# A change to a kernel

A Trainium2 kernel in raw Bass. Each change is traced through the code before it is run; then its result is given, and at the end why.

## The inputs

From the reference program:

~~~python
D_MODEL = 1024
BATCH = 1
SEQ = 1024
DEPTH = 1
DEC_BATCH = 8
DEC_SEQ = 1
PAST_LEN = 4096
PAGE_SIZE = 128
RET_HEADS = 4
RET_DK = 128
RET_DV = 256
FOX_HEADS = 8
FOX_HD = 64
RET_QK_W = RET_HEADS * RET_DK
RET_V_W = RET_HEADS * RET_DV
FOX_W = FOX_HEADS * FOX_HD
D_FF = 2816
CONV_W = 3
CHUNK = 128
Q_BLOCK = 128
ROPE_BASE = 10000.0
LN_EPS = 1e-5
GN_EPS = 1e-5
ALPHA = (2 * DEPTH) ** 0.25
BETA = (8 * DEPTH) ** -0.25
IN_SPLITS = (RET_QK_W, RET_QK_W, RET_V_W, RET_V_W, FOX_W, FOX_W, FOX_W, FOX_HEADS, D_MODEL, D_MODEL)
IN_COLS = sum(IN_SPLITS)
kernel_name = 'hybrid_retention_fox_convffn_step'
~~~

The reference program's inputs, by name, type and shape:

~~~text
x_prompt: float32 [1, 1024, 1024]
x_sample: float32 [8, 1, 1024]
cache_k: float32 [1, 320, 128, 8, 64]
cache_v: float32 [1, 320, 128, 8, 64]
cache_logf: float32 [1, 320, 128, 8]
state_ret: float32 [1, 8, 4, 128, 256]
state_conv: float32 [1, 8, 2, 2816]
page_table: int32 [8, 32]
w_in: float32 [1, 1024, 6664]
b_f: float32 [1, 8]
ret_gn_w: float32 [1, 1024]
ret_gn_b: float32 [1, 1024]
w_pa: float32 [1, 1024, 1024]
w_pb: float32 [1, 512, 1024]
w_o: float32 [1, 1024, 1024]
ln1_w: float32 [1, 1024]
ln1_b: float32 [1, 1024]
w_up: float32 [1, 1024, 2816]
w_gate: float32 [1, 1024, 2816]
conv_w: float32 [1, 3, 2816]
conv_b: float32 [1, 2816]
w_down: float32 [1, 2816, 1024]
ln2_w: float32 [1, 1024]
ln2_b: float32 [1, 1024]
~~~

## The kernel

This version passes the check below. Parts that the changes do not touch are left out, as marked.

~~~python
from contextlib import ExitStack
import numpy as np
import concourse.bass as bass
from concourse import mybir
F32 = mybir.dt.float32
F32R = mybir.dt.float32r
BF16 = mybir.dt.bfloat16
I32 = mybir.dt.int32
ACT = mybir.ActivationFunctionType
ALU = mybir.AluOpType
AX = mybir.AxisListType
P = 128
D = 1024
SEQ = 1024
NS = 8
T = SEQ + NS
KD = D // P
NCH = 3
TC = T // NCH
RH, DK, DV = 4, 128, 256
FH, HD = 8, 64
# ... lines 22 to 28 left out
QB = SEQ // P
C_RQ, C_RK, C_RV, C_RG = 0, 512, 1024, 2048
C_FQ, C_FK, C_FV, C_FF, C_GA, C_GB = 3072, 3584, 4096, 4608, 4616, 5640
RING = 2
# ... lines 33 to 48 left out
def job(base, parity, local):
    return base + local, (parity + local) % RING
def load_weight(g, eng, jb, src, kt=KD, m=P):
    j, slot = jb
    wait_apart(eng, g.w_split, j + 1, g.mm_chunk)
    eng.dma_start(g.w_raw[slot][:, 0:kt, 0:m], src).then_inc(g.w_land[slot], 16)
def split_hi(g, act, jb, kt=KD, m=P):
    j, slot = jb
    act.wait_ge(g.w_land[slot], (j - slot) * (16 // RING) + 16)
    act.wait_ge(g.mm_chunk, NCH * (j + 1))
    act.activation(g.w_hi[slot][:, 0:kt, 0:m], g.w_raw[slot][:, 0:kt, 0:m], ACT.Copy).then_inc(g.w_rounded, 1)
def split_lo(g, dve, jb, kt=KD, m=P):
    j, slot = jb
    dve.wait_ge(g.w_rounded, j + 1)
    dve.tensor_tensor(g.w_lo[slot][:, 0:kt, 0:m], g.w_raw[slot][:, 0:kt, 0:m],
                      g.w_hi[slot][:, 0:kt, 0:m].bitcast(F32), ALU.subtract).then_inc(g.w_split, 1)
def product(g, pe, jb, xh, xl, kt=KD, m=P, before=None, ready=None, after=None):
    j, slot = jb
    pe.wait_ge(g.w_split, RING + j + 1)
    for n in range(NCH):
        pe.wait_ge(g.bank_free[n], j + 1)
        if before:
            before(n)
        for k in range(kt):
            if ready and n == 0:
                ready(k)
            for i, (w, x) in enumerate(((g.w_hi, xh), (g.w_hi, xl), (g.w_lo, xh))):
                mm = pe.matmul(g.bank[n][0:m, 0:TC], w[slot][:, k, 0:m], x[:, k, chunk(n)],
                               start=(k == 0 and i == 0), stop=(k == kt - 1 and i == 2))
        mm.then_inc(g.mm_chunk, 1)
        if after:
            after(n)
def chunk_ready(g, eng, j, n):
    eng.wait_ge(g.mm_chunk, NCH * (RING + j) + n + 1)
# ... lines 83 to 115 left out
def prepare(nc, g, a, c, o):
    with ExitStack() as ctx:
        sb = lambda n, s, d=F32: ctx.enter_context(nc.sbuf_tensor(n, s, d))
        sem = lambda n: ctx.enter_context(nc.semaphore(n))
# ... lines 120 to 139 left out
        bank = g.bank
        sums = [*bank[0:NCH], bank[4]]
        x_in = a["x_prompt"].rearrange("a (t p) d -> (a t) p d", p=P)
        with nc.Block() as block:
            @block.sync
            def _(sp):
# ... lines 146 to 161 left out
            def _(pe):
                pe.nop().then_inc(x_turned, 2 * STAGES)
                pe.nop().then_inc(g.mm_chunk, NCH * RING)
                pe.wait_ge(const_land, 16)
                def turn(q, u, rows_n):
                    for half in range(2):
                        pe.wait_ge(x_split, q * 2 + half + 1)
                        for k in range(4):
                            mm = pe.transpose(bank[2 * (u % 2) + half][:, k * P:k * P + rows_n],
                                              stage[u][0:rows_n, (4 * half + k) * P:(4 * half + k + 1) * P],
                                              g.ident[0:rows_n, 0:rows_n])
                        mm.then_inc(x_turned, 1)
# ... lines 174 to 179 left out
                for n in range(4):
# ... lines 181 to 183 left out
                    for h in range(4):
                        mm = pe.transpose(bank[4 + n][:, h * P:(h + 1) * P], view[:, 4 * hg + h, :], g.ident[:])
                    mm.then_inc(rows_turned, 1)
# ... lines 187 to 189 left out
                for f in range(FT):
                    mm = pe.transpose(bank[3][:, f * 20:(f + 1) * 20], conv_rows[:, f * P:(f + 1) * P], g.ident[0:20, 0:20])
                mm.then_inc(conv_turned, 1)
                pe.wait_ge(const_land, 64)
                for n in range(4):
# ... lines 195 to 197 left out
                    if n < NCH:
                        pe.wait_ge(g.bank_free[n], 2)
                    for h in range(4):
                        pe.matmul(sums[n][:, h * P:(h + 1) * P], later_row[:], row_t[:, s, 4 * hg + h, :], start=True, stop=False)
                        mm = pe.matmul(sums[n][:, h * P:(h + 1) * P], total_b[s][:, 4 * hg + h, :], later_page[:], start=False, stop=True)
                    mm.then_inc(bias_mm, 1)
            @block.scalar
            def _(act):
# ... lines 206 to 225 left out
                for n in range(NCH):
                    chunk_ready(g, act, 0, n)
                    act.activation(z[:, chunk(n)], bank[n][0:FH, 0:TC], ACT.Identity, bias=bf_col[:]).then_inc(g.bank_free[n], 1)
# ... lines 229 to 242 left out
            def _(dve):
                dve.memset(g.eps[:], EPS)
                dve.nop().then_inc(x_split, 4)
                dve.nop().then_inc(g.w_split, RING)
                for n in range(NCH):
                    dve.nop().then_inc(g.bank_free[n], 1)
# ... lines 249 to 261 left out
                for s in range(2):
                    dve.wait_ge(rows_land[s], 16)
                    dve.tensor_reduce(total[s][:], rows[s][:].rearrange("p (r h) -> p h r", h=FH), AX.X, ALU.add).then_inc(total_done, 1)
                for n in range(NCH):
                    dve.wait_ge(g.bank_free[n], 2)
# ... lines 267 to 272 left out
            def _(pool):
# ... lines 274 to 280 left out
def fox(nc, g, a, c, o):
    with ExitStack() as ctx:
        sb = lambda n, s, d=F32: ctx.enter_context(nc.sbuf_tensor(n, s, d))
        sem = lambda n: ctx.enter_context(nc.semaphore(n))
# ... lines 285 to 298 left out
        bank = g.bank
# ... lines 300 to 318 left out
        with nc.Block() as block:
            @block.gpsimd
            def _(pool):
# ... lines 322 to 330 left out
            def _(sp):
# ... lines 332 to 345 left out
            def _(pe):
                with pe.Fori(0, NIT) as it:
                    for u in range(2):
# ... lines 349 to 352 left out
                        for n in range(NCH):
                            pe.wait_ge(g.bank_free[n], it * 6 + 3 * u + 5)
                        for t in range(QB + 1):
# ... lines 356 to 360 left out
                            mm = pe.transpose(b[0:n, P:2 * P], vT[:, t * P:t * P + n], g.ident[:])
                            if t == QB:
                                mm = pe.transpose(b[0:n, 2 * P:3 * P], q_new_t[:], g.ident[:])
                            mm.then_inc(turned, 1)
# ... lines 365 to 368 left out
                        def qk(s):
                            i, r = s // 2, s % 2
                            pe.wait_ge(expd, pair * STEPS + s + 1)
                            for piece in range(0, i + 1, 4):
                                n = min(4, i + 1 - piece)
                                out = bank[3 + 2 * (s % 2) + piece // 4]
                                last = piece + n == i + 1
                                pe.matmul(out[:, 0:n * P], q1[:, r, i * P:(i + 1) * P], k1[:, r, piece * P:(piece + n) * P],
                                          start=True, stop=False, skip_group_check=True)
                                mm = pe.matmul(out[:, 0:n * P], q2[:, r, i * P:(i + 1) * P], k2[:, r, piece * P:(piece + n) * P],
                                               start=False, stop=not last, skip_group_check=True)
                                if last:
                                    mm = pe.matmul(out[:, (n - 1) * P:n * P], ident_b[:], causal[:],
                                                   start=False, stop=True, skip_group_check=True)
                            mm.then_inc(logits, 1)
                        def turn_prob(s):
                            i = s // 2
                            pe.wait_ge(expd, pair * STEPS + s + 3)
                            for part in range(1 if i < 4 else 2):
                                done = pair * STEPS + s if part == 0 else pair * len(LONG) + LONG.index(s)
                                pe.wait_ge(pt_out[part], done + 1)
                                for n, blk in enumerate(range(4 * part, min(i + 1, 4 * part + 4))):
                                    mm = pe.transpose(bank[part][:, n * P:(n + 1) * P], prob[s % 2][:, blk * P:(blk + 1) * P], g.ident[:])
                                mm.then_inc(pt[part], 1)
                        def values(s):
# ... lines 394 to 398 left out
                            for blk in range(i + 1):
                                mm = pe.matmul(bank[2][:, 0:HD], prob_t[s % 2][:, blk, :], kv[u][:, blk, 1, r * HD:(r + 1) * HD],
                                               start=(blk == 0), stop=(blk == i))
                            mm.then_inc(pv, 1)
# ... lines 403 to 419 left out
                for t in range(QB + 1):
                    n = P if t < QB else NS
                    mm = pe.transpose(bank[3][0:n, t * FH:(t + 1) * FH], g.lf[:, t * P:t * P + n], g.ident[0:FH, 0:FH])
                mm.then_inc(lf_turned, 1)
            @block.scalar
            def _(act):
# ... lines 426 to 428 left out
                with act.Fori(0, NIT) as it:
                    for u in range(2):
                        pair = it * 2 + u
                        j0 = it * 6 + 1 + 3 * u
# ... lines 433 to 483 left out
            def _(dve):
# ... lines 485 to 501 left out
                with dve.Fori(0, NIT) as it:
                    for u in range(2):
                        pair = it * 2 + u
                        j0 = it * 6 + 1 + 3 * u
                        for w in range(3):
# ... lines 507 to 514 left out
                            for n in range(NCH):
# ... lines 516 to 525 left out
                                ins.then_inc(g.bank_free[n], 1)
                        for n in range(NCH):
                            chunk_ready(g, dve, j0 + 2, n)
                            dve.tensor_copy(vT[:, chunk(n)], bank[n][:, 0:TC]).then_inc(g.bank_free[n], 1)
# ... lines 530 to 556 left out
GRP = 2
NG = NPG // GRP
SLOTS = 4
# ... lines 560 to 569 left out
def retain(nc, g, a, c, o):
    with ExitStack() as ctx:
        sb = lambda n, s, d=F32: ctx.enter_context(nc.sbuf_tensor(n, s, d))
        sem = lambda n: ctx.enter_context(nc.semaphore(n))
# ... lines 574 to 604 left out
        bank = g.bank
# ... lines 606 to 632 left out
        with nc.Block() as block:
            @block.sync
            def _(sp):
# ... lines 636 to 649 left out
                def load_group(ring, land, used, cache, n, q, slot, ids):
                    sp.wait_ge(used, n * NG + q * SLOTS + slot + 1)
                    for p in range(GRP):
                        page = cache[ds(ids[slot * GRP + p], 1)].rearrange("n r h e -> (n r) (h e)")
                        sp.dma_start(ring[slot][:, p, :], page).then_inc(land[slot], 16)
# ... lines 655 to 683 left out
                for j in range(FH // 2):
                    sp.dma_start(g.fo_dram[j, :, SEQ:T], fos[:, j, :]).then_inc(fos_stored, 16)
                sp.wait_ge(fos_stored, 16 * (FH // 2))
            @block.gpsimd
            def _(pool):
                def all_max(n):
                    wait_apart(pool, maxed, n + 1, g.mm_chunk)
# ... lines 691 to 725 left out
            def _(pe):
                def cache_values(n, u, i, first):
                    slot = i % SLOTS
# ... lines 729 to 731 left out
                    pe.wait_ge(v_land[slot], n * (NG // SLOTS * GRP * 16) + (i // SLOTS + 1) * GRP * 16)
                    for p in range(GRP):
                        for j in range(4):
                            mm = pe.matmul(bank[7][32 * j:32 * j + 2, 0:P], score[u][:, i * GRP + p, 2 * j:2 * j + 2],
                                           vals[slot][:, p, j * P:(j + 1) * P], start=(first and p == 0), stop=False)
                    mm.then_inc(v_used, 1)
                def cache_tail(n, u):
# ... lines 739 to 742 left out
                    for j in range(4):
                        mm = pe.matmul(bank[7][32 * j:32 * j + 2, P:P + 1], psum_p[u][:, 2 * j:2 * j + 2],
                                       ones_col[:], start=True, stop=True)
                    mm.then_inc(pv, 1)
# ... lines 747 to 753 left out
                def body(h, last):
# ... lines 755 to 767 left out
                    for n in range(NCH):
                        pe.wait_ge(g.bank_free[n], h * NJ + J0 + 9)
                    pe.wait_ge(rot, h * 6 + 6)
                    for t in range(NB):
# ... lines 772 to 776 left out
                        for e in range(2):
                            mm = pe.transpose(b[0:n, (1 + e) * P:(2 + e) * P], rvT[:, e, t * P:t * P + n], g.ident[:])
                        mm.then_inc(rows_t, 1)
# ... lines 780 to 782 left out
                    def out(t):
# ... lines 784 to 789 left out
                        mm = pe.matmul(b[:, 0:DV], inner[:, t, :], vrows[:, t, :], start=True, stop=(t == 0))
                        if t:
                            mm = pe.matmul(b[:, 0:DV], qd[:, t, :], state[t % 3][:], start=False, stop=True)
                        mm.then_inc(o_mm, 1)
# ... lines 794 to 817 left out
                    for b_ in range(NS):
                        pe.wait_ge(s_new, h * NS + b_ + 1)
                        mm = pe.matmul(bank[3][0:NS, 0:DV], qmask[:, b_, :], st_s[:, b_, :], start=(b_ == 0), stop=(b_ == NS - 1))
                    mm.then_inc(o_mm, 1)
                    values_b(1)
                    product(g, pe, job(h * NJ + J0, 1, 8), g.xh, g.xl, after=lambda n: values_b(2 + n))
                    for t in range(NB):
# ... lines 825 to 827 left out
                        if t >= 2:
                            wait_apart(pe, rn_out, h * 2 * NB + 2 * t - 2, g.w_split)
                        for e in range(2):
                            mm = pe.transpose(b[:, e * P:e * P + n], vrows[0:n, t, e * P:(e + 1) * P], g.ident[0:n, 0:n])
                        mm.then_inc(rn_t, 1)
                        if t % 3 == 2:
                            values_b(5 + t // 3)
                    if last:
                        product(g, pe, job(h * NJ + J0, 1, 9), g.xh, g.xl, after=ending)
                    else:
                        for w in range(9, NJ + 3):
                            product(g, pe, job(h * NJ + J0, 1, w), g.xh, g.xl, after=lambda n, w=w: values_b(8 + 3 * (w - 9) + n))
                        product(g, pe, job(h * NJ + J0, 1, NJ + 3), g.xh, g.xl, after=ending)
# ... lines 841 to 843 left out
            def _(act):
# ... lines 845 to 847 left out
                def gate_of(j, j0, q, tile, b):
                    split_hi(g, act, job(j0, 1, j + 1))
                    at = b * T
                    act.wait_ge(gate_stored[b], q)
                    for n in range(NCH):
                        chunk_ready(g, act, j0 + j, n)
                        act.activation(gate_rows[:, at + n * TC:at + (n + 1) * TC], bank[n][:, 0:TC], ACT.Sigmoid).then_inc(g.bank_free[n], 1)
                    for n in range(NCH):
                        act.wait_ge(g.bank_free[n], j0 + (j + 2))
                    act.dma_start(g.gate_dram[ds(tile, 1)].rearrange("a p t -> (a p) t"), gate_rows[:, at:at + T]).then_inc(gate_stored[b], 16)
                for b in range(2):
                    act.nop().then_inc(gate_stored[b], 1)
                split_hi(g, act, job(J0, 1, 1))
                split_hi(g, act, job(J0, 1, 2))
# ... lines 862 to 864 left out
                def body(h, last):
                    nxt = lambda w: split_hi(g, act, job(h * NJ + J0, 1, w + 1))
                    for b in range(2):
                        gate_of(4 + b, h * NJ + J0, h * 32 + 17, h * 2 + (KD + b), b)
                    for w in (6, 7):
                        nxt(w)
                        for n in range(NCH):
                            chunk_ready(g, act, h * NJ + J0 + w, n)
                            if w == 6 and n == 0:
                                act.wait_ge(g_stored, h * 32)
                            act.activation(rvT[:, w - 6, chunk(n)], bank[n][:, 0:TC], ACT.Copy).then_inc(g.bank_free[n], 1)
# ... lines 876 to 908 left out
                    for w in (8, 9):
                        if w == 9:
                            nxt(9)
                        for n in range(NCH):
                            k = 3 * (w - 8) + n
                            chunk_ready(g, act, h * NJ + J0 + w, n)
                            act.wait_ge(gated, h * 6 + max(0, k - 1))
                            act.activation(sg[k % 2][:], bank[n][:, 0:TC], ACT.Silu).then_inc(g.bank_free[n], 1)
                        act.wait_ge(gated, h * 6 + 3 * (w - 7))
                        act.dma_start(g.g_dram[ds(h * 2 + (w - 8), 1)].rearrange("a p t -> (a p) t"), rvT[:, w - 8, :]).then_inc(g_stored, 16)
                    if not last:
# ... lines 920 to 931 left out
            def _(dve):
                def cache_logits(n, u, i):
                    if i < NG:
                        slot = i % SLOTS
                        if i == 0:
                            dve.wait_ge(qb_land[u], wide_count(n, u))
                        dve.wait_ge(k_land[slot], n * (NG // SLOTS * GRP * 16) + (i // SLOTS + 1) * GRP * 16)
                        dve.tensor_tensor(keys[slot][:], keys[slot][:], qb[u][:].unsqueeze(1).to_broadcast([P, GRP, FH * HD]), ALU.mult).then_inc(k_mult, 1)
                    if i >= 1:
                        slot = (i - 1) % SLOTS
                        dve.wait_ge(k_mult, n * NG + i)
                        dve.tensor_reduce(score[u][:, (i - 1) * GRP:i * GRP, :],
                                          keys[slot][:].rearrange("p g (h e) -> p g h e", e=HD), AX.X, ALU.add).then_inc(k_used, 1)
                def wide_count(n, u):
                    return (n - u) * 8 + 16
                def cache_max(n, u):
# ... lines 948 to 950 left out
                    dve.tensor_reduce(score[u][0:NS, NPG, :], new_prod[:].rearrange("p (h e) -> p h e", e=HD), AX.X, ALU.add).then_inc(biased, 1)
                    dve.wait_ge(biased, n * 2 + 1)
                    dve.wait_ge(k_used, (n + 1) * NG + SLOTS)
                    dve.tensor_tensor(score[u][:], score[u][:], g.dec_bias[:, ds(n, 1)].rearrange("p a s h -> p (a s) h"), ALU.add).then_inc(biased, 1)
# ... lines 955 to 959 left out
                def cache_sum(n, u):
                    dve.wait_ge(prob, n + 1)
                    dve.tensor_reduce(psum_p[u][:], score[u][:].rearrange("p s h -> p h s"), AX.X, ALU.add).then_inc(summed, 1)
# ... lines 963 to 975 left out
                split_lo(g, dve, job(J0, 1, 1))
# ... lines 977 to 987 left out
                def rotate(j, r0, w, n):
                    dst, scale, k, b = (rqT, rkT)[w], (1.0, DK ** -0.5)[w], 3 * w + n, bank[n]
                    chunk_ready(g, dve, j, n)
# ... lines 991 to 995 left out
                    ins.then_inc(g.bank_free[n], 1)
                    dve.wait_ge(g.bank_free[n], j + 2)
                    dve.tensor_tensor(dst[:, chunk(n)], t1[:], t2[:], ALU.add).then_inc(rot, 1)
                for w in range(3):
                    if w:
                        split_lo(g, dve, job(J0, 1, w + 1))
# ... lines 1002 to 1007 left out
                split_lo(g, dve, job(J0, 1, 4))
                cache_shift(0, 0)
                def body(h, last):
# ... lines 1011 to 1013 left out
                    def keys_b(e):
                        if not last:
                            for i in take(KEYS_B, e):
                                cache_logits(h * 2 + 2, 0, i)
                    nxt = lambda w: split_lo(g, dve, job(h * NJ + J0, 1, w + 1))
# ... lines 1019 to 1026 left out
                    for t in range(QB):
# ... lines 1028 to 1033 left out
                        else:
# ... lines 1035 to 1037 left out
                            dve.scalar_tensor_tensor(state[(t + 1) % 3][:], state[t % 3][:], hc[:, CDEC], b[:, P:P + DV], ALU.mult, ALU.add).then_inc(st_new, 1)
# ... lines 1039 to 1048 left out
                    dve.tensor_tensor(qmask[:], rqT[:, SEQ:T].unsqueeze(1).to_broadcast([P, NS, NS]), own_col[:], ALU.mult).then_inc(masks, 1)
                    dve.wait_ge(s_land, h * 16 + 16)
                    for b_ in range(NS):
                        dve.wait_ge(kv_s, h * NS + b_ + 1)
                        dve.scalar_tensor_tensor(st_s[:, b_, :], st_s[:, b_, :], hc[:, RDEC], bank[4 + b_ % 2][:, 0:DV], ALU.mult, ALU.add).then_inc(s_new, 1)
                    nxt(8)
                    keys_b(0)
                    for t in range(NB):
# ... lines 1057 to 1060 left out
                        wait_apart(dve, stat, h * NB + t + 1, g.mm_chunk)
# ... lines 1062 to 1065 left out
                    dve.tensor_scalar(mv[:, :, 1], mv[:, :, 1], EPS, None, ALU.add).then_inc(rstd_part, 1)
# ... lines 1067 to 1074 left out
                    for w in (8, 9):
                        if w == 9:
                            nxt(9)
                        for n in range(NCH):
                            k = 3 * (w - 8) + n
                            dve.wait_ge(g.bank_free[n], h * NJ + J0 + w + 2)
# ... lines 1081 to 1083 left out
                    if not last:
# ... lines 1085 to 1098 left out
                        cache_norm(h * 2 + 1)
                        cache_out(h * 2 + 1)
                heads(dve, body)
def tile_of(w, f, k0=0, kt=KD):
    return w.rearrange("a (k p) c -> p (a k) c", p=P)[:, k0:k0 + kt, ds(f * P, P)]
def finish(nc, g, a, c, o):
    JA = 13 + 10 * RH
    JB = JA + KD
    JO = JB + KD
    JF = JO + KD
    NT = QB + 1
    assert (NT + 2) * D <= 2 * KD * T
    KB = FH // 2
    LANDS = 4
    FIRST_RAW = 4
    sections, f0, j0 = [], 0, JF
# ... lines 1115 to 1122 stand in the diff
        at = nc.sbuf_base
        acc = sb("acc", [P, KD, T])
        mh = nc.alloc_sbuf_tensor_at("merged_hi", [P, KD, T], F32R, offset=at)
        at = nc.sbuf_base
        gh, gl = sb("moving_hi", [P, KD, T], F32R), sb("moving_lo", [P, KD, T], F32R)
        z = nc.alloc_sbuf_tensor_at("z", [P, KD, T], F32, offset=at)
        g_raw = nc.alloc_sbuf_tensor_at("gated_raw", [P, KD, T], F32, offset=at + KD * T * 4)
        raw = [g_raw[:, n, :] for n in range(KD)] + [z[:, KB + n, :] for n in range(KB)]
        y = [nc.alloc_sbuf_tensor_at(f"y{i}", [P, D], F32, offset=g.x_at + i * D * 4) for i in range(NT)]
        wide = [nc.alloc_sbuf_tensor_at(f"ln2_wide{i}", [P, D], F32, offset=g.x_at + (NT + i) * D * 4) for i in range(2)]
        stage = [sb(f"stage{i}", [P, T + 2]) for i in range(2)]
        gate = [sb(f"gate{i}", [P, T]) for i in range(2)]
        tmp = sb("chunk_tmp", [P, TC])
        ln_cols = sb("ln1_cols", [P, 2, KD])
        over = sb("one_over_width", [P, P])
        zsum, rstd = stage[0], stage[1]
# ... lines 1139 to 1143 left out
        bank = g.bank
        gate_land = [sem("gate_land0"), sem("gate_land1")]
        s_land, s_hi, s_lo, ln_land = [sem(f"raw_land{i}") for i in range(LANDS)], sem("stage_hi"), sem("stage_lo"), sem("ln_land")
# ... lines 1147 to 1150 left out
        fc_done, c1, conv, gelu, a_hi, a_lo = (sem(n) for n in ("fc_done", "conv_first", "conv_step", "gelu", "a_hi", "a_lo"))
# ... lines 1152 to 1156 left out
        mv2 = [sb(f"ln2_mean_var{i}", [P, 4]) for i in range(2)]
        with nc.Block() as block:
            @block.sync
            def _(sp):
                def load_gate(i):
                    if i >= 2:
                        for n in range(NCH):
                            sp.wait_ge(g.bank_free[n], JA + i)
# ... lines 1165 to 1173 left out
                sp.wait_ge(g.mm_chunk, NCH * (RING + JB))
# ... lines 1175 to 1178 left out
                for w, name in enumerate(("ln1_w", "ln1_b")):
                    sp.dma_start(ln_cols[:, w, :], a[name].rearrange("a (k p) -> p (a k)", p=P), allow_slow_non_contiguous=True).then_inc(ln_land, 16)
                sp.dma_start(o[11][:, :, 0, :], a["state_conv"][:, :, 1, :]).then_inc(y_stored, 16)
                with sp.Fori(0, FT) as f:
# ... lines 1183 to 1185 left out
                sp.wait_ge(g.mm_chunk, NCH * (RING + sections[-1][3]))
                for w, name in enumerate(("ln2_w", "ln2_b")):
                    sp.dma_start(wide[w][:], a[name].to_broadcast([P, D])).then_inc(ln_land, 16)
                for t in range(NT):
# ... lines 1190 to 1194 left out
                sp.wait_ge(y_stored, 16 * (NT + 1))
                sp.wait_ge(cr_stored, 32 * FT)
            @block.gpsimd
            def _(pool):
                pool.memset(over[:], 1.0 / D).then_inc(over_set, 1)
                with pool.Fori(0, KD // 2 - 1) as it:
                    for u in (1, 2):
                        load_weight(g, pool, job(it * 2 + JA, JA % 2, u), tile_of(a["w_pa"], it * 2 + u))
                load_weight(g, pool, job(JA + KD - 2, JA % 2, 1), tile_of(a["w_pa"], KD - 1))
                with pool.Fori(0, KD // 2) as it:
                    for u in range(2):
                        load_weight(g, pool, job(it * 2 + JB, JB % 2, u), tile_of(a["w_pb"], it * 2 + u, 0, KB), KB)
                with pool.Fori(0, KD // 2) as it:
                    for u in range(2):
                        load_weight(g, pool, job(it * 2 + JO, JO % 2, u), tile_of(a["w_o"], it * 2 + u))
                def up_and_gate(i, f0, ju):
                    for u, w in enumerate((a["w_up"], a["w_gate"])):
                        load_weight(g, pool, job(i * 2 + ju, ju % 2, u), tile_of(w, i + f0))
                for s, (f0, n, ju, jd) in enumerate(sections):
                    if s == 0:
                        up_and_gate(0, f0, ju)
                        for k in range(NCH):
                            pool.wait_ge(normed, (k + 1) * KD)
                            for t in range(KD):
                                ins = pool.tensor_scalar(acc[:, t, chunk(k)], z[:, t, chunk(k)], ln_cols[:, 1, t:t + 1], ALPHA, ALU.add, ALU.mult)
# ... lines 1220 to 1231 stand in the diff
                    for u in range(2):
                        product(g, pe, job(it * 2 + JA, JA % 2, u), gh, gl, ready=lambda k: pe.wait_ge(s_lo, k + 1))
                with pe.Fori(0, KD // 2) as it:
                    for u in range(2):
                        product(g, pe, job(it * 2 + JB, JB % 2, u), gh[:, 0:KB, :], gh[:, KB:2 * KB, :], KB,
                                ready=lambda k: pe.wait_ge(s_lo, KD + k + 1))
                pe.wait_ge(over_set, 1)
                of_m = dict(ready=lambda k: pe.wait_ge(m_lo, NCH * k + 1),
                            before=lambda n: pe.wait_ge(m_lo, NCH * (KD - 1) + n + 1) if n else None)
                def mean_of(n):
                    pe.wait_ge(z_summed, NCH * (KD - 1) + n + 1)
                    pe.matmul(bank[3 + n][:, 0:TC], over[:], zsum[:, chunk(n)], start=True, stop=True).then_inc(mean, 1)
                def var_of(n):
                    if n == 2:
                        pe.wait_ge(root, 1)
                    for k in range(KD):
                        pe.wait_ge(squared, n * KD + k + 1)
                        pe.matmul(bank[6 + n % 2][:, 0:TC], over[:], square(n * KD + k), start=(k == 0), stop=(k == KD - 1)).then_inc(var, 1)
                with pe.Fori(0, KD // 2 - 1) as it:
                    for u in range(2):
                        product(g, pe, job(it * 2 + JO, JO % 2, u), mh, gl, **of_m)
                product(g, pe, job(JO + KD - 2, JO % 2, 0), mh, gl, **of_m)
                product(g, pe, job(JO + KD - 2, JO % 2, 1), mh, gl, **of_m, after=lambda n: mean_of(n - 1) if n else None)
                mean_of(2)
                var_of(0)
                var_of(1)
                var_of(2)
                for f0, n, ju, jd in sections:
                    with pe.Fori(0, n) as i:
                        product(g, pe, job(i * 2 + ju, ju % 2, 0), g.xh, g.xl, before=lambda k: pe.wait_ge(h_lo, (k + 1) * KD))
# ... lines 1262 to 1279 stand in the diff
                    act.wait_ge(s_land[n % LANDS], 16 * (n // LANDS + 1))
                    act.activation(gh[:, n % KD, :], raw[n], ACT.Copy).then_inc(s_hi, 1)
                for n in range(KD):
                    if n == FIRST_RAW:
                        split_hi(g, act, job(JA, JA % 2, 1))
                    raw_hi(n)
                with act.Fori(0, KD // 2 - 1) as it:
                    for u in (2, 3):
                        split_hi(g, act, job(it * 2 + JA, JA % 2, u))
                split_hi(g, act, job(JB, JB % 2, 0), KB)
                for n in range(KD, KD + KB):
                    raw_hi(n)
                with act.Fori(0, KD // 2 - 1) as it:
                    for u in (1, 2):
                        split_hi(g, act, job(it * 2 + JB, JB % 2, u), KB)
                split_hi(g, act, job(JB + KD - 2, JB % 2, 1), KB)
                split_hi(g, act, job(JO, JO % 2, 0))
                with act.Fori(0, KD // 2) as it:
                    for u in range(2):
                        split_hi(g, act, job(it * 2 + JO, JO % 2, u + 1))
# ... lines 1300 to 1313 left out
                act.wait_ge(ln_land, 32)
# ... lines 1315 to 1326 left out
                for s, (f0, n, ju, jd) in enumerate(sections):
                    with act.Fori(0, n) as i:
                        f = i + f0
                        split_hi(g, act, job(i * 2 + ju, ju % 2, 1))
                        act.wait_ge(conv, f * 5)
                        act.wait_ge(cr_t, f)
                        act.activation(fc[:], g.conv_cols[:, ds(f, 1), :].rearrange("p a c -> p (a c)"), ACT.Copy).then_inc(fc_done, 1)
                        for k in range(NCH):
                            chunk_ready(g, act, i * 2 + ju, k)
                            act.activation(up[:, 2 + k * TC:2 + (k + 1) * TC], bank[k][:, 0:TC], ACT.Copy).then_inc(g.bank_free[k], 1)
                        for k in range(NCH):
                            act.wait_ge(g.bank_free[k], i * 2 + ju + 2)
                        act.wait_ge(fc_done, f + 1)
                        act.wait_ge(a_lo, f)
                        act.activation(act_in[:, 0:SEQ], up[:, 0:SEQ], ACT.Identity, scale=fc[:, 16:17], bias=fc[:, 19:20]).then_inc(c1, 1)
                        split_hi(g, act, job(i * 2 + ju, ju % 2, 2))
                        act.wait_ge(conv, f * 5 + 5)
                        act.activation(act_in[:, 0:T], act_in[:, 0:T], ACT.Gelu_apprx_tanh).then_inc(gelu, 1)
                        for k in range(NCH):
                            act.wait_ge(g.bank_free[k], i * 2 + ju + 3)
                        if s == 0:
                            act.wait_ge(h_scaled, NCH)
                        act.activation(gh[:, ds(i, 1), :].rearrange("p a t -> p (a t)"), act_in[:, 0:T], ACT.Copy).then_inc(a_hi, 1)
# ... lines 1350 to 1368 stand in the diff
                    dve.wait_ge(s_hi, n + 1)
                    dve.tensor_tensor(dst, raw[n], gh[:, n % KD, :].bitcast(F32), ALU.subtract).then_inc(s_lo, 1)
                def gated_product(it, u):
                    dve.wait_ge(gate_land[u], it * 16 + 16)
                    for n in range(NCH):
                        chunk_ready(g, dve, it * 2 + (JA + u), n)
                        dve.tensor_tensor(acc[:, ds(it * 2 + u, 1), chunk(n)].rearrange("p a t -> p (a t)"), bank[n][:, 0:TC], gate[u][:, chunk(n)], ALU.mult).then_inc(g.bank_free[n], 1)
                def merged(it, u):
                    dve.wait_ge(gate_land[u], it * 16 + (KD // 2 + 1) * 16)
                    for n in range(NCH):
                        i = (it * 2 + u) * NCH + n
                        j = it * 2 + (JB + u)
                        cols = lambda x: x[:, ds(it * 2 + u, 1), chunk(n)].rearrange("p a t -> p (a t)")
                        chunk_ready(g, dve, j, n)
                        dve.wait_ge(m_lo, i)
                        dve.tensor_tensor(tmp[:], bank[n][:, 0:TC], gate[u][:, chunk(n)], ALU.mult).then_inc(g.bank_free[n], 1)
                        dve.wait_ge(g.bank_free[n], j + 2)
                        dve.tensor_tensor(tmp[:], tmp[:], cols(acc), ALU.add).then_inc(m_sum, 1)
# ... lines 1387 to 1389 left out
                        dve.tensor_tensor(cols(gl), tmp[:], cols(mh).bitcast(F32), ALU.subtract).then_inc(m_lo, 1)
                LAST = KD // 2 - 1
                for n in range(KD):
                    if n == FIRST_RAW:
                        split_lo(g, dve, job(JA, JA % 2, 1))
                    raw_lo(n, gl[:, n, :])
                dve.memset(zsum[:], 0.0).then_inc(z_part, 1)
                with dve.Fori(0, LAST) as it:
                    for u in range(2):
                        gated_product(it, u)
                        split_lo(g, dve, job(it * 2 + JA, JA % 2, u + 2))
                gated_product(LAST, 0)
                split_lo(g, dve, job(JB, JB % 2, 0), KB)
                gated_product(LAST, 1)
                for n in range(KD, KD + KB):
                    raw_lo(n, gh[:, n - KD + KB, :])
                with dve.Fori(0, LAST) as it:
                    for u in range(2):
                        split_lo(g, dve, job(it * 2 + JB, JB % 2, u + 1), KB)
                        merged(it, u)
                split_lo(g, dve, job(JB + KD - 2, JB % 2, 1), KB)
                merged(LAST, 0)
                split_lo(g, dve, job(JO, JO % 2, 0))
# ... lines 1413 to 1416 left out
                def projected(it, u):
                    split_lo(g, dve, job(it * 2 + JO, JO % 2, u + 1))
                    for n in range(NCH):
# ... lines 1420 to 1422 left out
                        chunk_ready(g, dve, j, n)
                        dve.wait_ge(z_done, i)
                        dve.scalar_tensor_tensor(tmp[:], cols(g.xh).bitcast(F32), ALPHA, bank[n][:, 0:TC], ALU.mult, ALU.add).then_inc(g.bank_free[n], 1)
                        dve.wait_ge(g.bank_free[n], j + 2)
                        dve.scalar_tensor_tensor(cols(z), cols(g.xl).bitcast(F32), ALPHA, tmp[:], ALU.mult, ALU.add).then_inc(z_done, 1)
                        dve.wait_ge(z_done, i + 1)
                        dve.wait_ge(z_summed, i)
                        dve.tensor_tensor(zsum[:, chunk(n)], zsum[:, chunk(n)], cols(z), ALU.add).then_inc(z_summed, 1)
                with dve.Fori(0, KD // 2) as it:
                    for u in range(2):
                        projected(it, u)
                dve.wait_ge(ln_land, 32)
# ... lines 1435 to 1441 left out
                for n in range(NCH):
# ... lines 1443 to 1447 left out
                    for k in range(KD):
                        dve.wait_ge(h_hi, n * KD + k + 1)
                        dve.scalar_tensor_tensor(g.xl[:, k, chunk(n)], z[:, k, chunk(n)], ln_cols[:, 1, k:k + 1],
                                                 g.xh[:, k, chunk(n)].bitcast(F32), ALU.add, ALU.subtract).then_inc(h_lo, 1)
                dve.memset(up[:, 0:2], 0.0).then_inc(z_part, 1)
                for s, (f0, n, ju, jd) in enumerate(sections):
                    with dve.Fori(0, n) as i:
                        f = i + f0
                        split_lo(g, dve, job(i * 2 + ju, ju % 2, 1))
                        dve.wait_ge(a_lo, f)
                        old = fc[:, 0:2 * NS].rearrange("p (b w) -> p w b", w=2)
                        new = act_in[:, SEQ:T]
                        dve.wait_ge(a_hi, f)
                        dve.wait_ge(fc_done, f + 1)
                        dve.tensor_scalar(new, old[:, 0, :], fc[:, 16:17], fc[:, 19:20], ALU.mult, ALU.add).then_inc(conv, 1)
                        dve.wait_ge(c1, f + 1)
                        dve.scalar_tensor_tensor(act_in[:, 0:SEQ], up[:, 1:1 + SEQ], fc[:, 17:18], act_in[:, 0:SEQ], ALU.mult, ALU.add).then_inc(conv, 1)
                        dve.wait_ge(conv, f * 5 + 1)
                        dve.scalar_tensor_tensor(new, old[:, 1, :], fc[:, 17:18], new, ALU.mult, ALU.add).then_inc(conv, 1)
                        dve.wait_ge(conv, f * 5 + 3)
                        dve.scalar_tensor_tensor(act_in[:, 0:SEQ], up[:, 2:2 + SEQ], fc[:, 18:19], act_in[:, 0:SEQ], ALU.mult, ALU.add).then_inc(conv, 1)
                        dve.scalar_tensor_tensor(new, up[:, 2 + SEQ:2 + T], fc[:, 18:19], new, ALU.mult, ALU.add).then_inc(conv, 1)
                        split_lo(g, dve, job(i * 2 + ju, ju % 2, 2))
                        dve.wait_ge(gelu, f + 1)
                        for k in range(NCH):
                            chunk_ready(g, dve, i * 2 + ju + 1, k)
                            dve.tensor_tensor(act_in[:, chunk(k)], act_in[:, chunk(k)], bank[k][:, 0:TC], ALU.mult).then_inc(g.bank_free[k], 1)
# ... lines 1475 to 1499 stand in the diff
                    if t >= 2:
                        dve.wait_ge(y_norm, t - 1)
                    for half in range(2):
# ... lines 1503 to 1514 stand in the diff
                dve.tensor_tensor(y[QB][0:NS, :], y[QB][0:NS, :], wide[1][0:NS, :], ALU.add).then_inc(y_add, 1)
def w_in_tile(a, col, m=P):
    w = a["w_in"].rearrange("a (k p) c -> p (a k) c", p=P)
    return w[:, :, ds(col, m)]
def build_program(nc, a, c, o):
    with ExitStack() as ctx:
        sb = lambda n, s, d=F32: ctx.enter_context(nc.sbuf_tensor(n, s, d))
        sem = lambda n: ctx.enter_context(nc.semaphore(n))
        g = Shared()
        ps = lambda n, w: ctx.enter_context(nc.psum_tensor(n, [P, w], F32))
        g.pair = [ps("banks34", 1024), ps("banks56", 1024)]
        g.bank = ([ps(f"bank{n}", 512) for n in range(NCH)]
                  + [g.pair[i // 2][:, 512 * (i % 2):512 * (i % 2) + 512] for i in range(4)] + [ps("bank7", 512)])
        g.ident = sb("ident", [P, P])
        g.x_at = nc.sbuf_base
        g.xh, g.xl = sb("x_hi", [P, KD, T], F32R), sb("x_lo", [P, KD, T], F32R)
        g.conv_cols, g.eps = sb("conv_cols", [P, FT, 20]), sb("eps", [P, 1])
        g.w_raw = [sb(f"w_raw{i}", [P, KD, P]) for i in range(RING)]
        g.w_hi = [sb(f"w_hi{i}", [P, KD, P], F32R) for i in range(RING)]
        g.w_lo = [sb(f"w_lo{i}", [P, KD, P], F32R) for i in range(RING)]
        g.w_land = [sem(f"w_land{i}") for i in range(RING)]
        g.w_rounded, g.w_split, g.mm_chunk = sem("w_rounded"), sem("w_split"), sem("mm_chunk")
        g.bank_free = [sem(f"bank_free{n}") for n in range(NCH)]
# ... lines 1538 to 1541 left out
        g.fo_dram = nc.dram_tensor("fox_t_scratch", [FH // 2, P, T], F32).ap()
        g.q_dram = nc.dram_tensor("q_new_scratch", [NS, FH * HD], F32).ap()
        g.gate_dram = nc.dram_tensor("gate_t_scratch", [2 * KD, P, T], F32).ap()
        g.g_dram = nc.dram_tensor("gated_t_scratch", [KD, P, T], F32).ap()
        g.dec_bias = attention_part.enter_context(nc.sbuf_tensor("dec_bias", [P, NS, NPG + 1, FH], F32))
        fox_part = ExitStack()
        g.lf = fox_part.enter_context(nc.sbuf_tensor("logf", [FH, T], F32))
# ... lines 1549 to 1554 left out
_INS = ["x_prompt", "x_sample", "cache_k", "cache_v", "cache_logf", "state_ret", "state_conv", "page_table",
        "w_in", "b_f", "ret_gn_w", "ret_gn_b", "w_pa", "w_pb", "w_o", "ln1_w", "ln1_b",
        "w_up", "w_gate", "conv_w", "conv_b", "w_down", "ln2_w", "ln2_b"]
# ... lines 1558 to 1560 left out
def kernel(**inputs):
# ... lines 1562 to 1574 left out
    outs = [nc.dram_tensor(f"out_{i}_dram", shape, _mybir.dt.float32, kind="ExternalOutput").ap() for i, shape in enumerate(_OUTS)]
# ... lines 1576 to 1578 left out
~~~

## The check

Each version is built for the chip and then run in the instruction-level simulator with its race detector on. The run must end, and the outputs must be finite and agree with the reference within bounds. A version can fail by a data race, a semaphore race, a deadlock, NaN or inf, wrong values, a read of memory that it has not written, or a refusal by the build. The simulator fills memory that was never written with NaN and refuses most reads of bytes that still belong to an earlier tile.

## Change 1, to the kernel above

~~~diff
--- before.py
+++ after.py
@@ -1115,8 +1115,12 @@
     for n in (8, 7, 7):
         sections.append((f0, n, j0, j0 + 2 * n))
         f0, j0 = f0 + n, j0 + 2 * n + KD
-    JEND = j0
     assert f0 == FT
+    JT, KT = sections[-1][3], sections[-1][1]
+    THIRD = 3
+    EDGE = (0, 3 * P, 6 * P, T)
+    tail = [(i, i // KD, i % KD) for i in range(NCH * KD)]
+    turned_after = {KD * (t // THIRD + 1) + 1 + 2 * (t % THIRD): t for t in range(2 * THIRD)}
     with ExitStack() as ctx:
         sb = lambda n, s, d=F32: ctx.enter_context(nc.sbuf_tensor(n, s, d))
         sem = lambda n: ctx.enter_context(nc.semaphore(n))
@@ -1220,12 +1224,20 @@
                             ins.then_inc(h_scaled, 1)
                     with pool.Fori(1 if s == 0 else 0, n) as i:
                         up_and_gate(i, f0, ju)
-                    with pool.Fori(0, KD // 2) as it:
-                        for u in range(2):
-                            load_weight(g, pool, job(it * 2 + jd, jd % 2, u), tile_of(a["w_down"], it * 2 + u, f0, n), n)
-                for t in range(QB):
+                    if s < len(sections) - 1:
+                        with pool.Fori(0, KD // 2) as it:
+                            for u in range(2):
+                                load_weight(g, pool, job(it * 2 + jd, jd % 2, u), tile_of(a["w_down"], it * 2 + u, f0, n), n)
+                def add_row(t):
                     pool.wait_ge(y_mul, t + 1)
                     pool.tensor_tensor(y[t][:], y[t][:], wide[1][:], ALU.add).then_inc(y_add, 1)
+                for i, _, m in tail:
+                    load_weight(g, pool, job(JT, JT % 2, i), tile_of(a["w_down"], m, sections[-1][0], KT), KT)
+                    if i - 6 in turned_after:
+                        add_row(turned_after[i - 6])
+                for t in range(QB):
+                    if t not in [turned_after[i - 6] for i, _, _ in tail if i - 6 in turned_after]:
+                        add_row(t)
             @block.tensor
             def _(pe):
                 with pe.Fori(0, KD // 2) as it:
@@ -1262,18 +1274,37 @@
                         product(g, pe, job(i * 2 + ju, ju % 2, 1), g.xh, g.xl)
                         pe.wait_ge(cr_out, i + f0)
                         pe.transpose(bank[3][0:NS + 2, 0:P], up[:, SEQ:SEQ + NS + 2], g.ident[:]).then_inc(cr_t, 1)
-                    with pe.Fori(0, KD // 2) as it:
-                        for u in range(2):
-                            product(g, pe, job(it * 2 + jd, jd % 2, u), gh, gl, n, ready=lambda k: pe.wait_ge(a_lo, f0 + k + 1))
-                for k in range(NCH):
-                    pe.wait_ge(g.bank_free[k], JEND + 1)
-                for t in range(NT):
+                    if jd < JT:
+                        with pe.Fori(0, KD // 2) as it:
+                            for u in range(2):
+                                product(g, pe, job(it * 2 + jd, jd % 2, u), gh, gl, n, ready=lambda k: pe.wait_ge(a_lo, f0 + k + 1))
+                def turn_rows(t):
                     n = P if t < QB else NS
+                    pe.wait_ge(g.bank_free[0], JT + 1 + KD * (t // THIRD + 1))
                     if t >= 2:
                         pe.wait_ge(y_norm, t - 1)
                     for k in range(KD):
                         mm = pe.transpose(g.pair[t % 2][0:n, k * P:(k + 1) * P], acc[:, k, t * P:t * P + n], g.ident[:])
                     mm.then_inc(y_t, 1)
+                for i, third, m in tail:
+                    j, slot = job(JT, JT % 2, i)
+                    lo, hi = EDGE[third], EDGE[third + 1]
+                    pe.wait_ge(g.w_split, RING + j + 1)
+                    if i < NCH:
+                        pe.wait_ge(g.bank_free[i], JT + 1)
+                    else:
+                        pe.wait_ge(g.bank_free[0], JT + 1 + i - NCH + 1)
+                    for k in range(KT):
+                        if i == 0:
+                            pe.wait_ge(a_lo, sections[-1][0] + k + 1)
+                        for q, (w, x) in enumerate(((g.w_hi, gh), (g.w_hi, gl), (g.w_lo, gh))):
+                            mm = pe.matmul(bank[i % NCH][:, 0:hi - lo], w[slot][:, k, :], x[:, k, lo:hi],
+                                           start=(k == 0 and q == 0), stop=(k == KT - 1 and q == 2))
+                    mm.then_inc(g.mm_chunk, NCH)
+                    if i in turned_after:
+                        turn_rows(turned_after[i])
+                for t in range(2 * THIRD, NT):
+                    turn_rows(t)
             @block.scalar
             def _(act):
                 def raw_hi(n):
@@ -1350,19 +1381,32 @@
                         act.wait_ge(cr_t, f + 1)
                         act.wait_ge(cr_stored, f * 32)
                         act.activation(cr, bank[3][0:NS + 2, 0:P], ACT.Copy).then_inc(cr_out, 1)
-                    def down(it, last):
+                    def down(it):
                         for u in range(2):
-                            if not (last and u):
-                                split_hi(g, act, job(it * 2 + jd, jd % 2, u + 1))
-                    with act.Fori(0, KD // 2 - 1) as it:
-                        down(it, False)
-                    down(KD // 2 - 1, s == len(sections) - 1)
-                for t in range(NT):
+                            split_hi(g, act, job(it * 2 + jd, jd % 2, u + 1))
+                    if s < len(sections) - 1:
+                        with act.Fori(0, KD // 2) as it:
+                            down(it)
+                def root_rows(t):
                     n = P if t < QB else NS
                     act.wait_ge(y_var, t + 1)
                     act.activation(mv2[t % 2][0:n, 2:3], mv2[t % 2][0:n, 1:2], ACT.Sqrt, bias=g.eps[0:n]).then_inc(y_root, 1)
+                def norm_rows(t):
+                    n = P if t < QB else NS
                     act.wait_ge(y_bias, t + 1)
                     act.activation(y[t][0:n, :], g.pair[t % 2][0:n, :], ACT.Identity, scale=mv2[t % 2][0:n, 2:3], bias=mv2[t % 2][0:n, 3:4]).then_inc(y_norm, 1)
+                for i, _, _ in tail:
+                    if i < len(tail) - 1:
+                        split_hi(g, act, job(JT, JT % 2, i + 1), KT)
+                    if i - 2 in turned_after:
+                        root_rows(turned_after[i - 2])
+                    if i - 3 in turned_after:
+                        norm_rows(turned_after[i - 3])
+                for t in range(NT):
+                    if t not in [turned_after[i - 3] for i, _, _ in tail if i - 3 in turned_after]:
+                        if t not in [turned_after[i - 2] for i, _, _ in tail if i - 2 in turned_after]:
+                            root_rows(t)
+                        norm_rows(t)
             @block.vector
             def _(dve):
                 def raw_lo(n, dst):
@@ -1475,25 +1519,24 @@
                         dve.wait_ge(a_hi, f + 1)
                         dve.tensor_tensor(gl[:, ds(i, 1), :].rearrange("p a t -> p (a t)"), act_in[:, 0:T],
                                           gh[:, ds(i, 1), :].rearrange("p a t -> p (a t)").bitcast(F32), ALU.subtract).then_inc(a_lo, 1)
-                    def down(it, last):
+                    def down(it):
                         for u in range(2):
-                            if not (last and u):
-                                split_lo(g, dve, job(it * 2 + jd, jd % 2, u + 1))
+                            split_lo(g, dve, job(it * 2 + jd, jd % 2, u + 1))
                             for k in range(NCH):
                                 cols = acc[:, ds(it * 2 + u, 1), chunk(k)].rearrange("p a t -> p (a t)")
                                 chunk_ready(g, dve, it * 2 + jd + u, k)
                                 dve.tensor_tensor(cols, cols, bank[k][:, 0:TC], ALU.add).then_inc(g.bank_free[k], 1)
                     if s == 0:
                         dve.wait_ge(h_scaled, NCH)
-                    with dve.Fori(0, KD // 2 - 1) as it:
-                        down(it, False)
-                    down(KD // 2 - 1, s == len(sections) - 1)
-                dve.wait_ge(ln_land, 64)
+                    if s < len(sections) - 1:
+                        with dve.Fori(0, KD // 2) as it:
+                            down(it)
                 def scale_rows(t):
                     n = P if t < QB else NS
+                    dve.wait_ge(ln_land, 64)
                     dve.wait_ge(y_norm, t + 1)
                     dve.tensor_tensor(y[t][0:n, :], y[t][0:n, :], wide[0][0:n, :], ALU.mult).then_inc(y_mul, 1)
-                for t in range(NT):
+                def measure_rows(t):
                     n = P if t < QB else NS
                     v, st = mv2[t % 2], stats[t % 2]
                     dve.wait_ge(y_t, t + 1)
@@ -1503,12 +1546,27 @@
                         dve.bn_stats(st[0:n, half, :], g.pair[t % 2][0:n, half * 512:(half + 1) * 512]).then_inc(stat, 1)
                     dve.wait_ge(stat, 2 * t + 2)
                     dve.bn_aggr(v[0:n, 0:2], st[0:n].rearrange("p a s -> p (a s)")).then_inc(y_var, 1)
-                    if t >= 1:
-                        scale_rows(t - 1)
+                def invert_rows(t):
+                    n = P if t < QB else NS
+                    v = mv2[t % 2]
                     dve.wait_ge(y_root, t + 1)
                     dve.reciprocal(v[0:n, 2:3], v[0:n, 2:3]).then_inc(y_inv, 1)
                     dve.wait_ge(y_inv, t + 1)
                     dve.scalar_tensor_tensor(v[0:n, 3:4], v[0:n, 0:1], -1.0, v[0:n, 2:3], ALU.mult, ALU.mult).then_inc(y_bias, 1)
+                for i, third, m in tail:
+                    if i < len(tail) - 1:
+                        split_lo(g, dve, job(JT, JT % 2, i + 1), KT)
+                    lo, hi = EDGE[third], EDGE[third + 1]
+                    chunk_ready(g, dve, JT + i, NCH - 1)
+                    dve.tensor_tensor(acc[:, m, lo:hi], acc[:, m, lo:hi], bank[i % NCH][:, 0:hi - lo], ALU.add).then_inc(g.bank_free[0], 1)
+                    for after, step in ((1, measure_rows), (2, invert_rows), (3, scale_rows)):
+                        if i - after in turned_after:
+                            step(turned_after[i - after])
+                for t in range(2 * THIRD, NT):
+                    measure_rows(t)
+                    if t > 2 * THIRD:
+                        scale_rows(t - 1)
+                    invert_rows(t)
                 scale_rows(NT - 1)
                 dve.wait_ge(y_mul, NT)
                 dve.wait_ge(y_add, QB)
~~~

### Trace

**Step 1. The diff, hunk by hunk.**
- Setup: JEND goes; JT, KT, THIRD, EDGE, `tail` and `turned_after` appear.
- Pool: the last section's w_down loads become a static loop of 24, with `add_row` (y, wide[1], y_mul, y_add) mixed in.
- PE: the last down section runs as 24 column-third products into bank[i % 3], each adding NCH to mm_chunk. `turn_rows` (acc to pair[t % 2], y_t) is mixed in.
- ACT: `down` loses its `last` flag; `root_rows` and `norm_rows` (mv2, y, y_root, y_norm) are mixed in.
- DVE, first hunk: `down` is limited to the earlier sections; the ln_land wait moves into `scale_rows`.
- DVE, second hunk: `measure_rows`, `invert_rows`, `scale_rows` run at delays 1, 2, 3, then a rest loop.

**Step 2. Constants.** JA = 53, JB = 61, JO = 69, JF = 77. Sections are (0,8,77,93), (8,7,101,115), (15,7,123,137), so JT = 137 and KT = 7. EDGE = 0, 384, 768, 1032. A product is at most 384 fp32 columns, 1536 bytes, inside one 2 KiB bank. `tail` has i = 0..23. `turned_after` is {9:0, 11:1, 13:2, 17:3, 19:4, 21:5}.

**Step 3. Do all weight jobs still get split?** In the last section, `job(i * 2 + ju, ju % 2, 2)` at i = 6 gives job 137. The tail then splits i+1 for i < 23, jobs 138 to 160. Sections 0 and 1 split jd+1 to jd+8 in four trips, as the old 3+1 trips did. Slots are (1+i) % 2 for job 137+i, matching parity. The count is complete on ACT and DVE alike.

**Step 4. mm_chunk.** Its seed is 6, so after job 136 it is 6 + 3*137 = 417. Tail i adds 3, giving 420 + 3i. `chunk_ready(g, dve, JT + i, NCH - 1)` asks 3*(139+i)+3 = 420 + 3i, exactly product i. `split_hi` of job 137+i asks 3*(138+i) = 414 + 3i, which is product i-2, the previous user of that slot. The SP wait before loading wide is 3*(2+137) = 417: job 136, the last reader of g.xh and g.xl, is complete. Is an increment of 3 on a matmul legal? The Trainium skill's overview says compute semaphores increment by 1, yet the passing code adds 6 through a nop. The printed lines do not decide a build refusal, so this remains a small risk.

**Step 5. Banks 0 to 2.** bank_free[n] is 138 after job 136. i < 3 waits bank_free[i] ≥ 138. Later trips wait bank_free[0] ≥ 136 + i; DVE's add for i-3 brings it to 138 + (i-3) + 1 = 136 + i. At i = 3 that is 139, at i = 23 it is 159. Each bank is evacuated before PE rewrites it, and the neighbour product uses another bank.

**Step 6. acc and the transposes.** `turn_rows` waits `JT + 1 + KD * (t // THIRD + 1)`: 146, 154 or 162, reached after tail 7, 15, 23. Rows 0 to 2 cover columns 0..383, rows 3 to 5 cover 384..767. DVE meanwhile adds only into later columns, so the bytes are disjoint. Could PE overwrite bank 3 while ACT still reads `bank[3][0:NS + 2, 0:P]`? PE waits for w_split of job 138 or later. DVE makes it after w_rounded, and ACT issues that split after the cr copy; ScalarE's queue is strict FIFO. This closes.

**Step 7. y over x_hi/x_lo, now written earlier.** y[0] is written by norm_rows(0) only after y_bias, itself after y_t, which follows product 136 on PE, where matmuls complete in program order. wide[0] is guarded by `dve.wait_ge(ln_land, 64)` inside `scale_rows`, wide[1] by y_mul after it.

**Step 8. The interleave on first trips.**
- PE i = 9: product, then turn 0.
- DVE i = 10: measure 0, y_var 1.
- ACT i = 11: split job 149, then root 0. DVE i = 11: split_lo, add, invert 0.
- ACT i = 12: norm 0. DVE i = 12: measure 1, then scale 0 on y_norm ≥ 1.
- PE i = 13: turn 2 waits y_norm ≥ 1, given by ACT i = 12, whose split needed only product 11.

No cycle arises here. mv2[t % 2] and stats[t % 2] are reused behind `dve.wait_ge(y_norm, t - 1)`. Row 3 repeats the pattern with PE 17, DVE 18, 19, 20.

**Step 9. Last trips: does every row get every step?**
- ACT root: i-2 ≤ 21, so rows 0..5 in the loop. Norm: i-3 ≤ 20, rows 0..4. The rest loop runs norm 5, then root and norm for 6, 7, 8. Complete.
- Pool: i-6 ≤ 17, rows 0..3 at i = 15, 17, 19, 23; the rest loop adds 4..7. Complete.
- PE: rows 0..5 in the loop, 6..8 after. Complete.
- DVE measure: i-1 = 21 at i = 22, row 5. Invert: i-2 = 21 at i = 23, row 5.
- DVE scale: i-3 takes 9, 11, 13, 17, 19 at i = 12, 14, 16, 20, 22, so rows 0..4. Row 5 would need i = 24, but `tail` ends at 23.

**Step 10. Does the rest loop pick up scale 5?** At t = 6, `if t > 2 * THIRD:` is 6 > 6, false. At t = 7 it calls scale_rows(6), at t = 8 scale_rows(7), and then `scale_rows(NT - 1)` is row 8. Row 5 is never scaled.

**Step 11. Consequence.** y_mul is incremented for rows 0, 1, 2, 3, 4, 6, 7, 8: eight times. The next line is `dve.wait_ge(y_mul, NT)`, asking 9. Could a seed supply the ninth? The only printed increment is in `scale_rows`, and the pool's `y_mul, t + 1` fits a zero start. So DVE stops for ever, row QB is never added on DVE, and SP's final `y_stored, 16 * (NT + 1)` cannot be reached if its store of row QB waits for that add (the line is left out).

**Step 12. Is anything visible sooner?** add_row(5) waits y_mul ≥ 6, met by scale 6, so row 5 gets bias without weight; add_row(6) is met by scale 7, add_row(7) by scale 8. Each y row is still written by ACT before its add, because scale 6, 7 and 8 wait y_norm 7, 8, 9. These are wrong values in row block 5, but no race, and outputs are compared only if the run ends.

**Step 13. Weighing.** The missing scale of row 5 is certain on every schedule: 8 increments against a wait for 9. Wrong values in block 5 would be compared only afterwards. The increment of 3 on a matmul is the only other doubt, a weak one. The forecast is a hang at DVE's final wait on y_mul.

Verdict before the run: it deadlocks (chance of passing: 3 in 100).

### Result

The version deadlocked.

~~~text
DeadlockException: Deadlock detected!
simulate(): machine quiescent with 5 timeline(s) still parked — deadlock:
  The program has branches, so an instruction said to be still to come may never run.
  Core 0: DVE is stuck at I-13648 (EventSemaphore, just before kernel.py:1573): y_mul (Sem252) is 8 and must be >= 9. Everything found on this core that adds to it has run; DVE I-13646 (TensorTensor, kernel.py:1538) is the last in program order.
  Core 0: ACT is stuck at I-13656 (EventSemaphore, just after kernel.py:1397): barrier_Pool_Activation_PE_DVE_SP_release (Sem97) is 0 and must be >= 1. PL I-13665 (EventSemaphore) would add 4, but comes 1 instruction after I-13664, where PL is stuck.
  Core 0: PL is stuck at I-13664 (EventSemaphore, just after kernel.py:1233): barrier_Pool_Activation_PE_DVE_SP_gather (Sem96) is 2 and must be >= 4. SP I-13661 (Drain, just after kernel.py:1198) would add 1, but comes 3 instructions after I-9258, where SP is stuck; 1 more instruction would add to it.
  Core 0: SP is stuck at I-9258 (DMACopy, kernel.py:1198): y_add (Sem253) is 8 and must be >= 9. DVE I-13649 (TensorTensor, kernel.py:1573) would add 1, but comes 1 instruction after I-13648, where DVE is stuck.
  Core 0: PE is stuck at I-13658 (EventSemaphore, just after kernel.py:1287): barrier_Pool_Activation_PE_DVE_SP_release (Sem97) is 0 and must be >= 1. PL I-13665 (EventSemaphore) would add 4, but comes 1 instruction after I-13664, where PL is stuck.
~~~

## Trying a fix

Steps 9 to 11 found it. DVE parks with `y_mul` at 8 and needing 9, because `scale_rows(5)` is never called. That keeps `y_add` at 8 for SP. The new guard `if t > 2 * THIRD:` drops the call at t = 6; it must go.

~~~diff
--- before.py
+++ after.py
@@ -1565,6 +1565,5 @@
                 for t in range(2 * THIRD, NT):
                     measure_rows(t)
-                    if t > 2 * THIRD:
-                        scale_rows(t - 1)
+                    scale_rows(t - 1)
                     invert_rows(t)
                 scale_rows(NT - 1)
~~~

The rest loop now scales rows 5, 6 and 7, and the last call scales row 8, so `y_mul` reaches 9 in row order. At t = 6 the call waits for `y_norm` 6, which ACT gives after the inversion of row 5 at i = 23, so no cycle forms. `add_row(5)` now follows its own scaling. The remaining risk is a value fault or race that the hang hid, such as one in left-out lines; it looks small. Chance of passing: 93 in 100.

The patched version passed the check.

The run confirms that the program ends and its outputs agree with the reference; the patched version was not run on a chip. The patch cures the fault: the scaling of row 5 is real work, and its increment comes with it. Nothing of the change is given up, since the tail pipeline stays and the call sits between measure and invert, as in the kernel before the change.

## Why change 1 failed

The rule comes from the code: each row must be scaled once, and the one increment per row must add up to the NT of DVE's last wait on `y_mul`. Before the change one loop over all rows called `scale_rows(t - 1)` for every t from 1, and the call after it took the last row, so no row could fall between two loops. A chip would hang too, since no instruction can supply the ninth increment; the Trainium skill's page on debugging hangs lists unsatisfiable semaphore waits as a cause.

The trace in hindsight. The forecast was right, and steps 9 to 11 decided it; they hold. Step 11 left open whether the SP store depends on the DVE add, because those lines are left out; the message confirms it, with SP stuck on y_add. The doubt in step 4, an increment of 3 on a matmul, is settled for the build and the simulator: the failing version was built and ran past the tail, and the patched version passed with the increment unchanged. The wrong values that step 12 expects in row block 5 come from the same omission, and the patched version agrees with the reference.

To carry over. When a per-row loop is split into a delayed software pipeline plus a remainder loop, list for every step and delay which rows each part covers, especially the last pipelined row, and compare the total of increments with the final wait.
